# A change to a kernel

A Trainium2 kernel in raw Bass. Each change is traced through the code before it is run; then its result is given, and at the end why.

## The inputs

From the reference program:

~~~python
D_MODEL = 1024
BATCH = 1
SEQ = 512
DEPTH = 1
CHUNK = 64
N_MIXERS = 3
N_LAYERS_A = len(range(0, DEPTH, N_MIXERS))
N_LAYERS_B = len(range(1, DEPTH, N_MIXERS))
N_LAYERS_C = len(range(2, DEPTH, N_MIXERS))
RMS_EPS = 1e-6
D_FF = 4 * D_MODEL
CONV_W = 4
GDN_DK = 128
GDN_DV = 128
GDN_HEADS = D_MODEL // GDN_DK
GDN_QK = GDN_HEADS * GDN_DK
GDN_V = GDN_HEADS * GDN_DV
GDN_CONV_CH = 2 * GDN_QK + GDN_V
GDN_IN = GDN_CONV_CH + GDN_V + 2 * GDN_HEADS
S5_GROUP = 16
S5_GROUPS = D_MODEL // S5_GROUP
S5_STATE = 64
M2_INNER = 2 * D_MODEL
M2_HEAD_DIM = 64
M2_HEADS = M2_INNER // M2_HEAD_DIM
M2_GROUPS = 8
M2_HPG = M2_HEADS // M2_GROUPS
M2_STATE = 128
M2_BC = M2_GROUPS * M2_STATE
M2_CONV_CH = M2_INNER + 2 * M2_BC
M2_IN = M2_INNER + M2_CONV_CH + M2_HEADS
HEAD_DIM = 64
CONV_HEADS = 4
ATTN_HEADS = 8
SGU_HEADS = 4
CONV_W_2 = CONV_HEADS * HEAD_DIM
ATTN_W = ATTN_HEADS * HEAD_DIM
SGU_W = SGU_HEADS * HEAD_DIM
D_MIX = CONV_W_2 + ATTN_W + SGU_W
CONV_WIDTH = 3
def setup_inputs(seed=0):
    out = dict(first_inputs(seed))
    for name, value in second_inputs(seed + 1).items():
        if name != "x":
            out[name + "_2"] = value
    return out
def setup_inputs(seed=0):
    import zlib
    import numpy as np
    out = dict(_drawn_inputs(seed))
    spreads = {}
    factors = {'norm_mlp_g': 2.73,
     'gdn_o_norm_g': 3.709,
     'q_norm_g_2': 5.472,
     'k_norm_g_2': 7.43,
     'sgu_norm_g_2': 6.456,
     'sgu_b_2': 4.743,
     'norm3_g_2': 35.703}
    for name, (base, spread) in spreads.items():
        noise = np.random.default_rng([zlib.crc32(name.encode()), seed]).standard_normal(out[name].shape)
        drawn = base * np.exp(spread * noise) if base else spread * noise
        out[name] = __import__('jax').numpy.asarray(drawn.astype(out[name].dtype))
    for name, factor in factors.items():
        out[name] = (out[name] * factor).astype(out[name].dtype)
    return out
~~~

## The kernel

This version passes the check below. Parts that the changes do not touch are left out, as marked.

~~~python
from contextlib import ExitStack
import numpy as np
import concourse.bass as bass
from concourse import mybir
ACT = mybir.ActivationFunctionType
ALU = mybir.AluOpType
F32 = mybir.dt.float32
F32R = mybir.dt.float32r
P = 128
T = 512
D = 1024
KT = D // P
H = 8
C = T // P
EPS = 1e-6
# ... lines 16 to 21 left out
LN_EXP = "natural_log_exp_and_others"
# ... lines 23 to 44 left out
class Unit:
    def __init__(self, const, reg=0, per=0):
        if isinstance(reg, int):
            const, reg, per = const + reg * per, 0, 0
        assert per % 4 == 0
        self.const, self.reg, self.per = const, reg, per
    def plus(self, n):
        return Unit(self.const + n, self.reg, self.per)
    def number(self, n=0):
        return self.const + n if self.per == 0 else self.reg * self.per + (self.const + n)
    def half(self, n=0):
        return self.const // 2 + n if self.per == 0 else self.reg * (self.per // 2) + (self.const // 2 + n)
    def known_below(self, n):
        return self.per == 0 and self.const < n
def build(nc, a, out):
    ctx = ExitStack()
    with ctx:
# ... lines 62 to 77 left out
        work = sb("work", [P, 29 * T])
# ... lines 79 to 112 left out
        kcs, qc, vc, sq, dbeta = [W(0), W(14)], W(1), W(2), W(3), W(4)
# ... lines 114 to 121 left out
        S = W(28)[:, 0:P]
# ... lines 123 to 142 left out
        k_silu, q_silu, v_silu, g_silu = sem("k_silu"), sem("q_silu"), sem("v_silu"), sem("gate_silu")
        ksq_d, kap_d, lnk_d, sk_d = sem("k_squared"), sem("k_sums"), sem("k_ln"), sem("k_norm")
        ua_d, a_d, qsq_d, osum_d = (sem("decay_gap"), sem("decay_beta"), sem("q_squared"), sem("o_q_summed"))
        rhoc_d, tap3_d = sem("v_row_scale"), sem("first_taps")
        kk_d, qk_d, ktr_d, vtr_d = sem("kk_done"), sem("qk_done"), sem("k_transposed"), sem("v_transposed")
        dec_d, dm_d, eg_d = sem("decay_exp"), sem("decay_masked"), sem("eg_done")
# ... lines 149 to 234 left out
        def load_units(sp, first, last):
            with sp.Fori(first // 2, last // 2) as n:
# ... lines 237 to 244 left out
        def split_hi(act, u):
            act.wait_ge(w_in[u.const % 2], u.half(1) * 16)
            if not u.known_below(4):
                act.wait_ge(unit_done, slot_free(u))
            nc.scalar.activation(slot(u)[0][:], raw[u.const % 2][:], ACT.Copy).then_inc(hi_done, 1)
        def split_lo(dve, u):
            dve.wait_ge(hi_done, u.number(1))
            if not u.known_below(4):
                dve.wait_ge(unit_done, slot_free(u))
            hi, lo = slot(u)
            nc.vector.tensor_tensor(lo[:], raw[u.const % 2][:], hi[:].bitcast(F32), ALU.subtract).then_inc(lo_done, 1)
# ... lines 256 to 277 left out
        def run_unit(pe, u, mh, ml, gate=None, order=range(KT), freed=None):
            for _ in unit_steps(pe, u, mh, ml, gate, order, freed):
                pass
        @block.sync
        def _(sp):
# ... lines 283 to 349 left out
        def pe_qk(pe, j):
            kc = kcs[0]
            pe.wait_ge(q_silu, j + 1)
# ... lines 353 to 355 left out
            for c in range(C):
                last = nc.tensor.matmul(ch(ps[1], c), ch(kc, c), ch(qc, c), start=True, stop=True)
# ... lines 358 to 369 left out
        def x_group(pe, i, r, late, early):
# ... lines 371 to 380 left out
            if early:
# ... lines 382 to 402 left out
            if early:
# ... lines 404 to 410 left out
        def tx_group(pe, i, r, late, early):
# ... lines 412 to 414 left out
            if early or r < 2:
# ... lines 416 to 424 left out
            if early:
# ... lines 426 to 448 left out
            if early:
# ... lines 450 to 457 left out
        def pe_head_steps(pe, i):
            b = i - 1
            loop = not isinstance(i, int)
            early = loop or i < H
            past, ahead = loop or b > 0, loop or i + 1 < H
# ... lines 463 to 469 left out
            def x(r):
                return lambda: x_group(pe, i, r, True, early)
            def tx(r):
                def step():
                    tx_group(pe, i, r, True, early)
# ... lines 475 to 477 left out
            def w():
                pe.wait_ge(ttl_d, i * 3)
                if early:
# ... lines 481 to 483 left out
                    last = nc.tensor.matmul(ch(ps[1], c), ch(kb, c), ch(TT, c), start=True, stop=True)
                last.then_inc(w_d, 1)
                if ahead:
                    pe_ktr(pe, i + 1)
            def v(c):
                def step():
                    if c == 0:
                        pe.wait_ge(vb_d, i)
                    last = nc.tensor.matmul(ch(ps[3], c), ch(TT, c), ch(vb, c), start=True, stop=(c == 0))
                    if c > 0:
                        if c == 1:
                            pe.wait_ge(nw_d, i)
                        pe.wait_ge(s_d, b * 3 + c)
                        last = nc.tensor.matmul(ch(ps[3], c), ch(nw, c), S, start=False, stop=True)
                    last.then_inc(v_d, 1)
                    if c > 0:
                        if c == 1:
                            pe.wait_ge(qd_d, i)
                        nc.tensor.matmul(ch(ps[5], c), S, ch(qd, c), start=True, stop=False)
                    if c == 0 and ahead:
                        pe_kk(pe, i + 1)
                    if c == QK_AT_CHUNK and early:
                        pe_qk(pe, i)
                return step
            def os(c):
                def step():
                    pe.wait_ge(vn_d, b * 4 + c + 1)
                    if c == 0 and past:
                        pe.wait_ge(oln, b)
                        pe.wait_ge(o1_d, b)
                    if c < C - 1:
                        nc.tensor.matmul(ps[4][:, 0:P], ch(kd, c), ch(vn, c), start=True, stop=True).then_inc(su_d, 1)
                    last = nc.tensor.matmul(ch(ps[5], c), ch(vn, c), ch(qkd, c), start=(c == 0), stop=True)
                    if c == C - 1:
                        last.then_inc(o_d, 1)
                return step
            def norm():
                pe_norm(pe, b)
            return ([x(0), tx(0), vtr, x(1), tx(1), x(2), tx(2), w] + [s for c in range(C) for s in (v(c), os(c))]
                    + ([] if early else [norm]))
        def pe_first_steps(pe):
            def x(r):
                return lambda: x_group(pe, 0, r, False, True)
            def tx(r):
                def step():
                    tx_group(pe, 0, r, False, True)
                    if r == 0:
                        pe_ktr(pe, 1)
                        pe_kk(pe, 1)
# ... lines 533 to 541 stand in the diff
        def pe_out_steps(pe):
            pe.wait_ge(yl_d, H - 2)
            units = [unit_steps(pe, Unit(U_OUT1 + n), yh, yl) for n in range(5)]
            for unit in units[:2]:
                for _ in range(KT - 2):
                    next(unit)
                    yield
            pe.wait_ge(yl_d, H - 1)
            for unit in units[:2]:
                next(unit)
                yield
            pe.wait_ge(ttl_d, H * 3)
            for unit in units[2:]:
                if unit is units[4]:
                    pe.wait_ge(nw_d, H)
                for _ in range(KT - 1):
                    next(unit)
                    yield
            pe.wait_ge(yl_d, H)
            for unit in units:
                for _ in unit:
                    pass
            yield
        def pe_start(pe):
            def x_gate(k):
                pe.wait_ge(xl_done, k + 1)
            def units():
                for n in range(5):
                    yield from unit_steps(pe, Unit(n), xh, xl, x_gate if n == 0 else None)
            todo = units()
            gates = dict(zip((8, 12, 17, 21), pe_gate_steps(pe)))
            for n in range(5 * KT):
                if n in gates:
                    gates[n]()
                if n == KT:
                    pe.wait_ge(s_keep, 16)
                    pe.wait_ge(x_sq, KT - 1)
                    nc.tensor.matmul(ps[0][:], ones, accb, start=True, stop=True).then_inc(rs_mm, 1)
                if n == KK_FIRST_AT:
                    pe_ktr(pe, 0)
                    pe_kk(pe, 0)
                next(todo)
            for _ in todo:
                pass
            pe_qk(pe, 0)
        KK_FIRST_AT = 32
        def pe_period(pe, i, fill, steps, todo):
            for step, n in zip(steps, fill):
                step()
                for _ in range(n):
                    next(todo)
        def pe_gdn(pe):
# ... lines 594 to 599 left out
            for _ in range(FIRST_FILL[0]):
                next(todo)
            pe_period(pe, 1, FIRST_FILL[1:], pe_first_steps(pe) + pe_head_steps(pe, 1), todo)
            for _ in todo:
                pass
            with pe.Fori(2, H - 1) as i:
                todo = units(i)
                pe_period(pe, i, FILL, pe_head_steps(pe, i), todo)
                for _ in todo:
                    pass
            todo = units(H - 1)
            pe_period(pe, H - 1, SHORT_FILL, pe_head_steps(pe, H - 1), todo)
            for _ in todo:
                pass
            out_steps = pe_out_steps(pe)
            pe_period(pe, H, LAST_FILL, pe_head_steps(pe, H), out_steps)
            next(out_steps)
        def pe_mlp(pe, base, g, x0, first, freed=None):
            for n in range(KT):
                u = Unit(base + n, g, 16)
                if first and n == 0:
# ... lines 621 to 641 left out
        def pe_pair_steps(pe, i):
# ... lines 643 to 679 left out
            def attend():
# ... lines 681 to 684 left out
                for kb, (_, _, at) in enumerate(ZAT):
# ... lines 686 to 716 left out
        def pe_att(pe, i, head, project):
# ... lines 718 to 740 left out
            for at, step in enumerate(pe_pair_steps(pe, i)):
                step()
                for _ in range(ATT_FILL[at]):
                    next(todo)
# ... lines 745 to 747 left out
            for _ in todo:
                pass
        def pe_conv_sgu(pe):
# ... lines 751 to 760 left out
            for _ in range(KT // 2):
                next(last_unit)
# ... lines 763 to 772 left out
            for _ in last_unit:
                pass
# ... lines 775 to 789 left out
        def _(pool):
# ... lines 791 to 798 left out
        def _(pe):
# ... lines 800 to 814 left out
            for unit in firsts:
                for _ in range(4):
                    next(unit)
            for unit in firsts:
                for _ in unit:
                    pass
# ... lines 821 to 826 left out
        def act_rstd(act, n, src, dst, scale):
            act.wait_ge(rs_mm, n)
            nc.scalar.activation(dst, src, ACT.Ln, scale=scale, bias=EPS).then_inc(lnd, 1)
            act.wait_ge(lnd, n)
            nc.scalar.activation(dst, dst, ACT.Exp, scale=-0.5).then_inc(rst, 1)
        def act_gate_steps(act):
            def s1():
# ... lines 834 to 836 left out
                nc.scalar.activation(small[:, 64:96], small[:, 64:96], ACT.Exp, scale=-1.0).then_inc(g_act, 1)
                act.wait_ge(g_act, 3)
                nc.scalar.activation(small[:, 64:96], small[:, 64:96], ACT.Ln, bias=1.0).then_inc(g_act, 1)
                nc.scalar.activation(small[:, 128:160], small[:, 32:64], ACT.Exp, scale=-1.0).then_inc(g_act, 1)
# ... lines 841 to 849 left out
        def act_rows(act, i):
            for s, dst in ((0, grow), (1, brow)):
                src = rows[s][:, bass.ds(i, 1), :].rearrange("c a t -> (c a) t").partition_broadcast(P)
                act.dma_start(c3(dst), src).then_inc(rows_in, 16)
        def act_ksq(act, j):
            act.wait_ge(ktr_d, j + 1)
            if j > 0:
                act.wait_ge(kap_d, j * 3)
            if j > 1:
                act.wait_ge(kbkd_d, j - 1)
            nc.scalar.activation(ksq, ps[2][:], ACT.Square).then_inc(ksq_d, 1)
            nc.scalar.activation(ktoks[j % 2], ps[2][:], ACT.Copy).then_inc(ktok_d, 1)
        def act_decay(act, j):
            dec = decs[j % 2]
            act.wait_ge(rows_in, j * 32 + 32)
            if j > 1:
                act.wait_ge(qkd_d, j - 1)
            for c in range(C):
                ins = nc.scalar.activation(ch(dec, c), ch(grow, c), ACT.Relu, scale=-1.0, bias=tc(0, c, j))
            ins.then_inc(ua_d, 1)
            act.wait_ge(ua_d, j + 1)
            nc.scalar.activation(dec, dec, ACT.Exp, scale=-1.0).then_inc(dec_d, 1)
        def act_eg(act, j):
            if j > 1:
                act.wait_ge(qd_d, j - 1)
            nc.scalar.activation(egs[j % 2], grow, ACT.Exp).then_inc(eg_d, 1)
        def act_knorm(act, j):
            kap, sqk = kaps[j % 2], sqks[j % 2]
            act.wait_ge(kap_d, j * 3 + 3)
            if j > 1:
                act.wait_ge(bsk_d, j - 1)
            nc.scalar.activation(sqk, kap, ACT.Ln).then_inc(lnk_d, 1)
            act.wait_ge(lnk_d, j + 1)
            nc.scalar.activation(sqk, sqk, ACT.Exp, scale=0.5).then_inc(sk_d, 1)
        def act_osh(act, i):
            act.wait_ge(osum_d, i)
            if i > 1:
                act.wait_ge(oss_d, i - 1)
            nc.scalar.activation(osh, osq, ACT.Copy).then_inc(osh_d, 1)
        def act_onorm(act, i):
            act.wait_ge(oss_d, i)
            nc.scalar.activation(osq, ps[4][:], ACT.Ln, scale=1.0 / P, bias=EPS * EPS * P).then_inc(oln, 1)
            act.wait_ge(oln, i)
            nc.scalar.activation(osq, osq, ACT.Exp, scale=-0.5).then_inc(ors, 1)
        def act_tap(act, sec, j):
            u, at = unit_of(sec, j), conv_at(sec, j)
            act.wait_ge(evac[u.const % 2], u.half(1))
            if sec == 1 and j > 1:
                act.wait_ge(kk_d, j)
                act.wait_ge(k_kept, j - 1)
            if sec == 0 and j > 0:
                act.wait_ge(qk_d, j)
                act.wait_ge(qd_d, j)
            if sec == 2 and j > 0:
                act.wait_ge(vtr_d, j)
            buf = (qc, kcs[now(j)], vc)[sec]
            nc.scalar.activation(buf, xpad[:, 3:3 + T], ACT.Copy, scale=cwall[:, sec * TAPS + 3, j:j + 1]).then_inc(tap3_d, 1)
        def act_silu(act, sec, j):
            buf = (qc, kcs[now(j)], vc)[sec]
            act.wait_ge(conv_st, conv_at(sec, j) * 3 + 3)
            nc.scalar.activation(buf, buf, ACT.Silu).then_inc((q_silu, k_silu, v_silu)[sec], 1)
        def act_start(act):
            s1, s2, s3 = act_gate_steps(act)
            act.wait_ge(g_pe, 1)
            split_hi(act, Unit(3))
            s1()
            act_tap(act, 1, 0)
            s2()
            split_hi(act, Unit(4))
            s3()
            act_tap(act, 1, 1)
            act_silu(act, 1, 0)
            act.wait_ge(g_dma, 16)
            act_rows(act, 0)
            act_silu(act, 1, 1)
            act_tap(act, 0, 0)
            split_hi(act, Unit(5))
            act_silu(act, 0, 0)
            act.preload_act_table_set(LN_EXP)
# ... lines 929 to 934 stand in the diff
        def act_gdn(act, i):
            b = i - 1
            first = 4 * i + 2 if i < H else U_OUT1 + 2
            def xcopy():
                act.wait_ge(xg_d, 3 * i + 3)
                if b > 0:
                    act.wait_ge(txg_d, 3 * i)
                nc.scalar.activation(Xl[HD:], ps[0][HD:, 0:C * HD], ACT.Copy).then_inc(xs6_d, 1)
            def tcopy():
                act.wait_ge(tl_d, 2 * b + 1)
                if b > 0:
                    act.wait_ge(xg_d, 3 * i)
                else:
                    act.wait_ge(t_zero, 1)
                t64 = T64.rearrange("p (c t) -> p c t", c=C)
                for lo in (0, 32):
                    q = slice(lo, lo + 32)
                    ins = nc.scalar.activation(t64[q, :, q], Tis[0].rearrange("p (c t) -> p c t", c=C)[q], ACT.Copy)
                ins.then_inc(t64_d, 1)
            def vn_copy(c):
                act.wait_ge(v_d, b * 4 + c + 1)
                if c == 0:
                    act.wait_ge(rhoc_d, i)
                nc.scalar.activation(ch(vn, c), ch(ps[3], c), ACT.Copy, scale=rhoc[:, c:c + 1]).then_inc(vn_d, 1)
            def token_k():
                act.wait_ge(ktok_d, i)
                if b > 0:
                    act.wait_ge(w_d, b)
                    act.wait_ge(su_d, b * 3)
                for c in range(C):
                    if c < C - 1:
                        nc.scalar.activation(ch(kd, c), ch(ktoks[b % 2], c), ACT.Copy, scale=tc(3, c, b))
                    if c > 0:
                        ins = nc.scalar.activation(ch(kb, c), ch(ktoks[b % 2], c), ACT.Copy, scale=tc(2, c, b))
                ins.then_inc(kbkd_d, 1)
            def token_v():
                act.wait_ge(vtr_d, i)
                act.wait_ge(bsk_d, i)
                if b > 0:
                    act.wait_ge(v_d, b * 4)
                for c in range(C):
                    ins = nc.scalar.activation(ch(vb, c), ch(ps[3], c), ACT.Copy, scale=bsk[:, c:c + 1])
                ins.then_inc(vb_d, 1)
            def rows_of(j):
# ... lines 979 to 1044 stand in the diff
                act_yh(act, i)
        def act_yh(act, i):
            act.wait_ge(yb_d, i)
            nc.scalar.activation(yh[:, bass.ds(i - 1, 1), :], yb.unsqueeze(1), ACT.Copy).then_inc(yh_d, 1)
        def act_nw(act, i):
            act.wait_ge(w_d, i)
            if i > 1:
                act.wait_ge(v_d, (i - 1) * 4)
            nc.scalar.activation(nw[:, P:], ps[1][:, P:], ACT.Copy, scale=-1.0).then_inc(nw_d, 1)
        def act_gs(act, i):
            u = u_g(i - 1)
            if i > 1:
                act.wait_ge(yb_d, i - 1)
            act.wait_ge(evac[u.const % 2], u.half(1))
            nc.scalar.activation(gs, graw, ACT.Silu).then_inc(g_silu, 1)
        act_nrm = [KT]
        def act_norm_tile(act, m, b, half, gname):
            n = act_nrm[0]
            act_nrm[0] += 1
            act.wait_ge(evac[b], half)
            nc.scalar.activation(xh[:, m, :], h[:, m, :], ACT.Copy, scale=pc(gname, m)).then_inc(xh_done, 1)
            if n > KT:
                act.wait_ge(accs_t, n - KT)
            nc.scalar.activation(W(26), h[:, m, :], ACT.Square).then_inc(sqs, 1)
            if gname == "fn_g":
                if m > 0:
                    act.wait_ge(sums2, m)
                nc.scalar.activation(sq2, h[:, m, :], ACT.Square, scale=pc("fin_g", m)).then_inc(sqs2, 1)
        def act_mlp(act, base, g, first, last, gname):
            for n in range(KT):
                u = Unit(base + n, g, 16)
                split_hi(act, u.plus(2))
                if first and n == 0:
                    act_rstd(act, 2 if base == U_FF1 else 3, ps[0][:], rstd, 1.0 / D)
                cnt = hid_count(base, g) + n
                act.wait_ge(evac[u.const % 2], u.half(1))
                if not isinstance(cnt, int) or cnt > 0:
                    act.wait_ge(yl_done, cnt)
                nc.scalar.activation(hs, hr, ACT.Square).then_inc(hid_sq, 1)
                act.wait_ge(hid_sq, cnt + 1)
                nc.scalar.activation(yh[:, n, :], hs, ACT.Copy).then_inc(hid_h, 1)
            for n in range(KT):
                u = Unit(base + KT + n, g, 16)
                if exists(u.plus(2)):
                    split_hi(act, u.plus(2))
                if last and base == U_FF1 and n == KT - 1:
                    act.wait_ge(p_in, 16)
                    act.wait_ge(y_free, 1)
                    nc.scalar.activation(ph, praw, ACT.Copy).then_inc(p_hi, 1)
# ... lines 1094 to 1096 left out
        def act_rsqrt(act, buf, src, scale, summed, summed_n, ln_sem, rs_sem, n):
            act.wait_ge(summed, summed_n)
            nc.scalar.activation(buf, src, ACT.Ln, scale=scale, bias=EPS).then_inc(ln_sem, 1)
            act.wait_ge(ln_sem, n)
            nc.scalar.activation(buf, buf, ACT.Exp, scale=-0.5).then_inc(rs_sem, 1)
        def act_proj(act, n):
            u = U_PLE + n
            split_hi(act, Unit(u + 2))
# ... lines 1105 to 1115 left out
        def act_att(act, i, head, project):
# ... lines 1117 to 1119 left out
            def hi(n):
                split_hi(act, Unit(U_ATT + n + 2, i, 4))
            def soft(n):
# ... lines 1123 to 1128 left out
                nc.scalar.activation(az[n], az[n], ACT.Exp, scale=-1.0).then_inc(ez_d, 1)
# ... lines 1130 to 1141 left out
            def square(n):
# ... lines 1143 to 1146 left out
                nc.scalar.activation((qs, ks)[n], (qr, kr)[n], ACT.Square).then_inc(qk_sq, 1)
# ... lines 1148 to 1198 left out
        def act_conv_sgu(act):
# ... lines 1200 to 1203 left out
            for t in range(2):
                act.wait_ge(gelu_d, 3 + t)
                nc.scalar.activation((qs, ks)[t], ch5(uv, 2 + t), ACT.Square).then_inc(sg_sq, 1)
            split_hi(act, Unit(U_CONV + 6))
            act.preload_act_table_set(LN_EXP)
# ... lines 1209 to 1214 left out
            split_hi(act, Unit(U_CONV + 7))
# ... lines 1216 to 1220 left out
        def act_final(act):
            act_rstd(act, 4, ps[0][:], rstd, 1.0 / D)
            for n in range(KT):
                u = Unit(U_GATE + n)
                if exists(u.plus(2)):
                    split_hi(act, u.plus(2))
# ... lines 1227 to 1229 left out
        def _(act):
            act.preload_act_table_set(LN_EXP)
            split_hi(act, Unit(0))
            act.wait_ge(s_par, 16)
            for k in range(KT):
                if k % 2 == 0:
                    act.wait_ge(s_x[k // 2], 16)
                nc.scalar.activation(xh[:, k, :], h[:, k, :], ACT.Copy, scale=pc("mix_g", k)).then_inc(xh_done, 1)
            act.wait_ge(s_wab, 16)
            nc.scalar.activation(wh[3][:, 0:P], W(21)[:, 0:P], ACT.Copy).then_inc(g_act, 1)
            split_hi(act, Unit(1))
            for k in range(KT):
                nc.scalar.activation(W(11 + k), h[:, k, :], ACT.Square).then_inc(sqs, 1)
            split_hi(act, Unit(2))
# ... lines 1244 to 1247 left out
            for n in range(KT):
                u = Unit(U_OUT1 + n)
                for ahead in OUT_AHEAD[n]:
                    split_hi(act, u.plus(ahead))
# ... lines 1252 to 1262 left out
            for n in range(KT):
                u = Unit(U_OUT2 + n)
                split_hi(act, u.plus(2))
# ... lines 1266 to 1309 left out
        def dve_taps(dve, sec, j):
            buf, at = (qc, kcs[now(j)], vc)[sec], conv_at(sec, j)
            dve.wait_ge(tap3_d, at + 1)
            for n, t in enumerate((2, 1, 0)):
                if n > 0:
                    dve.wait_ge(conv_st, at * 3 + n)
                nc.vector.scalar_tensor_tensor(out=buf, in0=xpad[:, t:t + T], scalar=cwall[:, sec * TAPS + t, j:j + 1], in1=buf,
                                               op0=ALU.mult, op1=ALU.add).then_inc(conv_st, 1)
                yield
        def dve_take_head(dve, sec, j):
            u, at = unit_of(sec, j), conv_at(sec, j)
            dve.wait_ge(unit_done, u.number(1))
            if at > 0:
                dve.wait_ge(conv_st, 3 * at)
                dve.wait_ge(tap3_d, at)
            nc.vector.tensor_tensor(xpad[:, 3:3 + T], acc[u.const % 2][:], xrstd, ALU.mult).then_inc(evac[u.const % 2], 1)
        def dve_gate(dve, j):
            u = u_g(j)
            dve.wait_ge(unit_done, u.number(1))
            if j > 0:
                dve.wait_ge(g_silu, j)
            nc.vector.tensor_tensor(graw, acc[u.const % 2][:], xrstd, ALU.mult).then_inc(evac[u.const % 2], 1)
        def dve_beta(dve, j):
            dec = decs[j % 2]
            dve.wait_ge(dec_d, j + 1)
            if j > 0:
                dve.wait_ge(lt_d, j)
            nc.vector.tensor_tensor(dbeta, dec, brow, ALU.mult).then_inc(a_d, 1)
            dve.wait_ge(a_d, j + 1)
            nc.vector.tensor_tensor(c3(dec), c3(dec), over_chunks(tri), ALU.mult).then_inc(dm_d, 1)
        def dve_knorm(dve, j):
            kap, rho = kaps[j % 2], rhos[j % 2]
            dve.wait_ge(ksq_d, j + 1)
            if j > 1:
                dve.wait_ge(lnk_d, j - 1)
                dve.wait_ge(rhoc_d, j - 1)
            nc.vector.tensor_reduce(kap, c3(ksq), mybir.AxisListType.X, ALU.add).then_inc(kap_d, 1)
            dve.wait_ge(kap_d, j * 3 + 1)
            nc.vector.tensor_scalar(kap, kap, EPS, None, ALU.add).then_inc(kap_d, 1)
            dve.wait_ge(kap_d, j * 3 + 2)
            nc.vector.reciprocal(rho, kap).then_inc(kap_d, 1)
        def dve_lt(dve, j):
            Lt, rho = Lts[now(j)], rhos[j % 2]
            dve.wait_ge(kk_d, j + 1)
            dve.wait_ge(a_d, j + 1)
            dve.wait_ge(kap_d, j * 3 + 3)
            if j > 1:
                dve.wait_ge(xg_d, 3 * j)
                dve.wait_ge(l_kept, j - 1)
            for c in range(C):
                ins = nc.vector.scalar_tensor_tensor(out=ch(Lt, c), in0=ch(kk_bank(j), c), scalar=rho[:, c:c + 1],
                                                     in1=ch(dbeta, c), op0=ALU.mult, op1=ALU.mult)
            ins.then_inc(lt_d, 1)
# ... lines 1363 to 1384 left out
        def dve_masks(dve, i, r, late, early):
            dve.wait_ge(xg_d, 3 * i + r + 1)
            if late and r == 0:
                if i > 1:
                    dve.wait_ge(txg_d, 3 * i)
                ins = nc.vector.tensor_tensor(packed(Xl, 4), chunk_halves(ps[0][:, 0:P], 4, 0), level_mask(4), ALU.mult)
            elif late and r == 1:
                dve.wait_ge(txg_d, 3 * i + 1)
                ins = nc.vector.tensor_scalar(Xl[:, 0:P], ps[0][:, 0:P], -1.0, None, ALU.mult)
            if early:
                ins = nc.vector.tensor_tensor(packed(Xe, r + 1), chunk_halves(ps[2][:, 0:P], r + 1, 0),
                                              level_mask(r + 1), ALU.mult)
            ins.then_inc(xsg_d, 1)
        def dve_updates(dve, i, r, late, early):
            b, e = i - 1, i
            dve.wait_ge(txg_d, 3 * i + r + 1)
            if late and r == 0:
                half = chunk_halves(Tis[0], 4, 0)
                nc.vector.tensor_tensor(half, packed(ps[1], 4), half, ALU.add).then_inc(tl_d, 1)
            elif late and r == 1:
                one, two = slice(0, 32), slice(32, HD)
                dst = T64.rearrange("p (c t) -> p c t", c=C)[two, :, one]
                nc.vector.tensor_copy(dst, ps[1][two, 0:P].rearrange("p (c t) -> p c t", c=C)).then_inc(tl_d, 1)
                for lo in (0, HD):
                    dst = c3(TT)[lo:lo + 32, :, lo + 32:lo + HD]
                    ins = nc.vector.transpose(dst, ps[1][lo + 32:lo + HD, 0:P].rearrange("p (c t) -> p c t", c=C))
                ins.then_inc(ttl_d, 1)
            elif late:
                dst = c3(TT)[0:HD, :, HD:]
                src = ps[2][0:HD, 0:C * HD].rearrange("p (c t) -> p c t", c=C)
                nc.vector.tensor_scalar(dst, src, -1.0, None, ALU.mult).then_inc(ttl_d, 1)
            if early:
                Ti = Tis[now(e)]
                to = 0 if r == 2 else now(e)
                if to != now(e):
                    dve.wait_ge(t64_d, e)
                    dve.wait_ge(ttl_d, 3 * b + 1)
                    dve.wait_ge(te_d, 4 * e + 3)
                    nc.vector.tensor_copy(chunk_halves(Tis[0], 3, 1), chunk_halves(Ti, 3, 1)).then_inc(ti_over, 1)
                    dve.wait_ge(ti_over, e)
                nc.vector.tensor_tensor(chunk_halves(Tis[to], r + 1, 0), packed(ps[1][:, 2 * P:], r + 1),
                                        chunk_halves(Ti, r + 1, 0), ALU.add).then_inc(te_d, 1)
                dve.wait_ge(te_d, 4 * e + r + 2)
                nc.vector.transpose(Tts[to], Tis[to]).then_inc(tte_d, 1)
            if late and r == 0:
                dve.wait_ge(tl_d, 2 * b + 1)
                if b == 0:
                    dve.wait_ge(t_zero, 1)
                else:
                    dve.wait_ge(v_d, 4 * b)
                for lo in range(0, P, 32):
                    q = slice(lo, lo + 32)
                    ins = nc.vector.transpose(diagonal(TT, q), Tis[0].rearrange("p (c t) -> p c t", c=C)[q])
                ins.then_inc(ttl_d, 1)
# ... lines 1439 to 1444 left out
        def dve_start(dve):
            s1, s2a, s2b, s2c, s3 = dve_gate_steps(dve)
            taps = dve_taps(dve, 1, 0)
            s1()
            dve_take_head(dve, 1, 0)
            s2a()
            next(taps)
            s2b()
            next(taps)
            s2c()
            next(taps)
            s3()
            split_lo(dve, Unit(3))
            dve_take_head(dve, 1, 1)
            for _ in dve_taps(dve, 1, 1):
                pass
            split_lo(dve, Unit(4))
            dve_take_head(dve, 0, 0)
            for _ in dve_taps(dve, 0, 0):
                pass
            dve_knorm(dve, 0)
            split_lo(dve, Unit(5))
            dve_beta(dve, 0)
            dve.wait_ge(s_cst, 16)
            dve_lt(dve, 0)
            dve_take_head(dve, 2, 0)
            dve_pairs(dve, 0)
            dve_ti(dve, 0)
        def dve_gdn(dve, i):
            b, early = i - 1, i < H
            first = 4 * i + 2 if i < H else U_OUT1 + 2
            def scales():
                if b > 0:
                    dve.wait_ge(vn_d, b * 4)
                nc.vector.tensor_copy(rhoc, rhos[b % 2]).then_inc(rhoc_d, 1)
                dve.wait_ge(sk_d, i)
                if b > 0:
                    dve.wait_ge(vb_d, b)
                nc.vector.tensor_tensor(bsk.unsqueeze(2), sqks[b % 2].unsqueeze(2), tab5[:, C:2 * C, b:b + 1],
                                        ALU.mult).then_inc(bsk_d, 1)
            def state(c):
                dve.wait_ge(su_d, b * 3 + c + 1)
                if c == 0:
                    nc.vector.tensor_copy(S, ps[4][:, 0:P]).then_inc(s_d, 1)
                else:
                    dve.wait_ge(s_d, b * 3 + c)
                    nc.vector.scalar_tensor_tensor(out=S, in0=S, scalar=tc(4, c, b), in1=ps[4][:, 0:P],
                                                   op0=ALU.mult, op1=ALU.add).then_inc(s_d, 1)
            if i == 1:
                dve_qkd(dve, 0)
                v_taps = dve_taps(dve, 2, 0)
                dve_masks(dve, 0, 0, False, True)
                dve_gate(dve, 0)
                next(v_taps)
                dve_updates(dve, 0, 0, False, True)
                next(v_taps)
                dve_masks(dve, 0, 1, False, True)
                next(v_taps)
                dve_updates(dve, 0, 1, False, True)
                split_lo(dve, Unit(first))
                dve_masks(dve, 0, 2, False, True)
                dve_knorm(dve, 1)
                dve_beta(dve, 1)
                dve_updates(dve, 0, 2, False, True)
                dve_lt(dve, 1)
                dve_pairs(dve, 1)
                dve_ti(dve, 1)
                scales()
# ... lines 1513 to 1572 stand in the diff
                dve.wait_ge(oss_d, i - 1)
            nc.vector.tensor_tensor(osl, osq, osh.bitcast(F32), ALU.subtract).then_inc(osl_d, 1)
        def dve_osum(dve, i):
            dve.wait_ge(osq_d, i)
            dve.wait_ge(qsq_d, i)
            nc.vector.tensor_tensor(osq, osq, sq, ALU.add).then_inc(osum_d, 1)
        def dve_o1(dve, i):
            dve.wait_ge(ors, i)
            nc.vector.tensor_tensor(yb, ps[5][:], osq, ALU.mult).then_inc(o1_d, 1)
        def dve_yb(dve, i):
            dve.wait_ge(o1_d, i)
            dve.wait_ge(g_silu, i)
            nc.vector.scalar_tensor_tensor(out=yb, in0=yb, scalar=pc("onorm_g"), in1=gs, op0=ALU.mult,
                                           op1=ALU.mult).then_inc(yb_d, 1)
        def dve_yl(dve, i):
            b = i - 1
            dve.wait_ge(yh_d, i)
            nc.vector.tensor_tensor(yl[:, bass.ds(b, 1), :], yb.unsqueeze(1),
                                    yh[:, bass.ds(b, 1), :].bitcast(F32), ALU.subtract).then_inc(yl_d, 1)
        tile_n = [KT]
        def dve_stream_tile(dve, m, u, gname):
            dve_stream_add(dve, m, u)
            if gname is not None:
                dve_stream_norm(dve, m, gname)
        def dve_stream_add(dve, m, u):
            b = u.const % 2
            dve.wait_ge(unit_done, u.number(1))
            nc.vector.tensor_tensor(h[:, m, :], accumulator(u)[:], h[:, m, :], ALU.add).then_inc(evac[b], 1)
        def dve_stream_norm(dve, m, gname):
            n = tile_n[0]
            tile_n[0] += 1
            dve.wait_ge(xh_done, n + 1)
            nc.vector.scalar_tensor_tensor(out=xl[:, m, :], in0=h[:, m, :], scalar=pc(gname, m),
                                           in1=xh[:, m, :].bitcast(F32), op0=ALU.mult, op1=ALU.subtract).then_inc(xl_done, 1)
            dve.wait_ge(sqs, n + 1)
            if m == 0:
                ins = nc.vector.tensor_copy(accb, W(26))
            else:
                dve.wait_ge(accs_t, n - KT)
                ins = nc.vector.tensor_tensor(accb, accb, W(26), ALU.add)
            ins.then_inc(accs_t, 1)
            if gname == "fn_g":
                dve.wait_ge(sqs2, m + 1)
                if m == 0:
                    ins = nc.vector.tensor_copy(sum2, sq2)
                else:
                    dve.wait_ge(sums2, m)
                    ins = nc.vector.tensor_tensor(sum2, sum2, sq2, ALU.add)
                ins.then_inc(sums2, 1)
        def dve_mlp(dve, base, g, first, last, gname):
            for n in range(KT):
                u = Unit(base + n, g, 16)
                b = u.const % 2
                split_lo(dve, u.plus(2))
                cnt = hid_count(base, g) + n
                dve.wait_ge(unit_done, u.number(1))
                if first and n == 0:
# ... lines 1630 to 1636 left out
            for n in range(KT):
                u = Unit(base + KT + n, g, 16)
                if exists(u.plus(2)):
                    split_lo(dve, u.plus(2))
# ... lines 1641 to 1648 left out
        def dve_att(dve, i, head, project):
# ... lines 1650 to 1652 left out
            def lo(n):
                split_lo(dve, Unit(U_ATT + n + 2, i, 4))
# ... lines 1655 to 1706 left out
            if not head:
                split_lo(dve, Unit(U_PLE + 2))
                split_lo(dve, Unit(U_PLE + 3))
# ... lines 1710 to 1781 left out
        def dve_conv_sgu(dve):
# ... lines 1783 to 1793 left out
            split_lo(dve, Unit(U_CONV + 6))
# ... lines 1795 to 1802 left out
            split_lo(dve, Unit(U_CONV + 7))
# ... lines 1804 to 1810 left out
        def dve_final(dve):
# ... lines 1812 to 1818 left out
            for n in range(KT):
                u = Unit(U_GATE + n)
                if exists(u.plus(2)):
                    split_lo(dve, u.plus(2))
# ... lines 1823 to 1826 left out
        def _(dve):
            nc.vector.memset(xpad[:, 0:3], 0.0).then_inc(zp, 1)
            split_lo(dve, Unit(0))
# ... lines 1830 to 1836 left out
            split_lo(dve, Unit(1))
# ... lines 1838 to 1846 left out
            split_lo(dve, Unit(2))
# ... lines 1848 to 1855 left out
            dve_osum(dve, H)
            dve_osl(dve, H)
            dve_o1(dve, H)
            dve_yb(dve, H)
            dve_yl(dve, H)
            for n in range(KT):
# ... lines 1862 to 1865 left out
                for ahead in OUT_AHEAD[n]:
                    split_lo(dve, u.plus(ahead))
# ... lines 1868 to 1878 left out
            for n in range(KT):
                u = Unit(U_OUT2 + n)
                split_lo(dve, u.plus(2))
# ... lines 1882 to 1955 left out
~~~

## The check

Each version is built for the chip and then run in the instruction-level simulator with its race detector on. The run must end, and the outputs must be finite and agree with the reference within bounds. A version can fail by a data race, a semaphore race, a deadlock, NaN or inf, wrong values, a read of memory that it has not written, or a refusal by the build. The simulator fills memory that was never written with NaN and refuses most reads of bytes that still belong to an earlier tile.

## Change 1, to the kernel above

~~~diff
--- before.py
+++ after.py
@@ -533,9 +533,9 @@
                 return step
             return [x(0), tx(0), x(1), tx(1), x(2), tx(2)]
         QK_AT_CHUNK = 3
-        FILL = [2, 2, 0, 2, 2, 2, 2, 3, 2, 2, 2, 2, 2, 2, 2, 3]
+        FILL = [3, 3, 0, 3, 3, 3, 3, 2, 1, 2, 1, 2, 1, 2, 1, 2]
         FIRST_FILL = [2, 1, 1, 1, 1, 1, 1] + [2, 2, 0, 1, 2, 1, 2, 1, 2, 1, 2, 1, 2, 1, 2, 2]
-        SHORT_FILL = [2, 2, 0, 1, 2, 1, 2, 2, 1, 2, 1, 2, 1, 2, 1, 2]
+        SHORT_FILL = [2, 2, 0, 2, 2, 2, 2, 2, 1, 2, 1, 1, 1, 1, 1, 2]
         LAST_FILL = [1, 2, 0, 1, 2, 1, 2, 1, 1, 1, 2, 1, 2, 1, 2, 5, 10]
         OUT_AHEAD = ((5,), (5,), (5,), (5,), (), (), (), (2,))
         assert sum(FILL) == sum(FIRST_FILL) == 4 * KT and sum(SHORT_FILL) == 3 * KT and sum(LAST_FILL) == 5 * (KT - 1)
@@ -929,6 +929,9 @@
             act_ksq(act, 0)
             act_decay(act, 0)
             act_eg(act, 0)
+            act.wait_ge(a_d, 1)
+            act.wait_ge(eg_d, 1)
+            act_rows(act, 1)
             act_tap(act, 2, 0)
             act.wait_ge(s_keep, 16)
             nc.scalar.activation(ones_r, ones, ACT.Copy).then_inc(ones_d, 1)
@@ -979,66 +982,69 @@
                 act.wait_ge(a_d, j)
                 act.wait_ge(eg_d, j)
                 act_rows(act, j)
+            def head_sq():
+                act.wait_ge(q_silu, i)
+                if b > 0:
+                    act.wait_ge(osum_d, b)
+                nc.scalar.activation(sq, qc, ACT.Square, scale=EPS ** 0.5 * P).then_inc(qsq_d, 1)
+            ahead, early = i + 1 < H, i < H
+            if b > 0:
+                act_osh(act, b)
             split_hi(act, Unit(first))
             if i == 1:
-                rows_of(1)
                 act_ksq(act, 1)
                 act_knorm(act, 0)
                 act_decay(act, 1)
                 act_eg(act, 1)
                 act_silu(act, 2, 0)
                 act.preload_act_table_set(LN_EXP)
-            if i + 1 < H:
-                rows_of(i + 1)
+                rows_of(2)
             token_k()
-            act.wait_ge(q_silu, i)
-            if b > 0:
-                act.wait_ge(osum_d, b)
-            nc.scalar.activation(sq, qc, ACT.Square, scale=EPS ** 0.5 * P).then_inc(qsq_d, 1)
-            if b > 0:
-                act_osh(act, b)
             tcopy()
             token_v()
+            if ahead:
+                act_decay(act, i + 1)
+                act_eg(act, i + 1)
+            if early:
+                act_knorm(act, i)
+            if ahead:
+                act_tap(act, 1, i + 1)
             split_hi(act, Unit(first + 1))
             if b > 0:
                 act_onorm(act, b)
-            if i + 1 < H:
-                act_tap(act, 1, i + 1)
             xcopy()
+            if ahead:
+                act_silu(act, 1, i + 1)
+                act_ksq(act, i + 1)
+            act_gs(act, i)
+            if early:
+                act_tap(act, 0, i)
+            split_hi(act, Unit(first + 2))
+            act_nw(act, i)
+            if early:
+                act_silu(act, 0, i)
+            else:
+                act.preload_act_table_set(LN_EXP)
+            vn_copy(0)
+            head_sq()
             if b > 0:
                 act_yh(act, b)
-            if i + 1 < H:
-                act_decay(act, i + 1)
-                act_eg(act, i + 1)
-            if i < H:
-                act_knorm(act, i)
-            if i + 1 < H:
-                act_silu(act, 1, i + 1)
-            act_nw(act, i)
-            split_hi(act, Unit(first + 2))
-            if i + 1 < H:
-                act_ksq(act, i + 1)
-            vn_copy(0)
-            act_gs(act, i)
-            if i < H:
-                act_tap(act, 0, i)
-            else:
-                act.preload_act_table_set(LN_EXP)
             vn_copy(1)
-            if i < H:
-                act_silu(act, 0, i)
+            if early:
+                split_hi(act, Unit(first + 3))
             vn_copy(2)
-            if i < H:
-                split_hi(act, Unit(first + 3))
+            if early:
                 act_tap(act, 2, i)
             vn_copy(3)
-            if i < H:
-                act_silu(act, 2, i)
-                act.preload_act_table_set(LN_EXP)
             act.wait_ge(o_d, i)
             if b > 0:
                 act.wait_ge(o1_d, b)
             nc.scalar.activation(osq, ps[5][:], ACT.Square).then_inc(osq_d, 1)
+            if early:
+                act_silu(act, 2, i)
+                act.preload_act_table_set(LN_EXP)
+            if i + 2 < H:
+                rows_of(i + 2)
             if i == H:
                 act_osh(act, i)
                 act_onorm(act, i)
@@ -1513,60 +1519,57 @@
             else:
                 dve_qkd(dve, b)
                 scales()
+            ahead = i + 1 < H
+            if b > 0:
+                dve_osum(dve, b)
             dve_masks(dve, i, 0, True, early)
             if i > 1:
+                dve_gate(dve, b)
                 split_lo(dve, Unit(first))
             dve_updates(dve, i, 0, True, early)
-            if i > 1:
-                dve_gate(dve, b)
-            dve_masks(dve, i, 1, True, early)
             if b > 0:
-                dve_osum(dve, b)
+                dve_osl(dve, b)
             dve.wait_ge(eg_d, i)
             nc.vector.tensor_tensor(qd[:, P:], qc[:, P:], egs[b % 2][:, P:], ALU.mult).then_inc(qd_d, 1)
-            if b > 0:
-                dve_osl(dve, b)
+            dve_masks(dve, i, 1, True, early)
+            if ahead:
+                dve_take_head(dve, 1, i + 1)
+            split_lo(dve, Unit(first + 1))
             dve_updates(dve, i, 1, True, early)
-            split_lo(dve, Unit(first + 1))
+            if ahead:
+                for _ in dve_taps(dve, 1, i + 1):
+                    pass
             if early:
                 dve_masks(dve, i, 2, True, early)
-            if i + 1 < H:
-                dve_take_head(dve, 1, i + 1)
-            dve_updates(dve, i, 2, True, early)
             if b > 0:
                 dve_o1(dve, b)
-            if i + 1 < H:
-                for _ in dve_taps(dve, 1, i + 1):
-                    pass
-            if b > 0:
                 dve_yb(dve, b)
-            if i + 1 < H:
-                dve_beta(dve, i + 1)
-            split_lo(dve, Unit(first + 2))
-            if b > 0:
-                dve_yl(dve, b)
-            if i + 1 < H:
-                dve_knorm(dve, i + 1)
-                dve_lt(dve, i + 1)
-            state(0)
+            dve_updates(dve, i, 2, True, early)
             if early:
                 dve_take_head(dve, 0, i)
-            if i + 1 < H:
+            if ahead:
+                dve_knorm(dve, i + 1)
+            if early:
+                for _ in dve_taps(dve, 0, i):
+                    pass
+            split_lo(dve, Unit(first + 2))
+            state(0)
+            if ahead:
+                dve_beta(dve, i + 1)
+                dve_lt(dve, i + 1)
+            state(1)
+            if early:
+                dve_take_head(dve, 2, i)
+                split_lo(dve, Unit(first + 3))
+            state(2)
+            if ahead:
                 dve_pairs(dve, i + 1)
                 dve_ti(dve, i + 1)
             if early:
-                q_taps = dve_taps(dve, 0, i)
-                next(q_taps)
-            state(1)
-            if early:
-                next(q_taps)
-                next(q_taps)
-                split_lo(dve, Unit(first + 3))
-            state(2)
-            if early:
-                dve_take_head(dve, 2, i)
                 for _ in dve_taps(dve, 2, i):
                     pass
+            if b > 0:
+                dve_yl(dve, b)
         def dve_osl(dve, i):
             dve.wait_ge(osh_d, i)
             if i > 1:
~~~

### Trace

1. The hunks in order:
   - Hunk 1 changes `FILL` and `SHORT_FILL`, which set how many unit steps PE issues after each head step. `LAST_FILL` and `FIRST_FILL` stay.
   - Hunk 2 adds `act_rows(act, 1)` in `act_start`, behind waits on `a_d` and `eg_d`. It touches `grow`, `brow` and `rows_in`.
   - Hunk 3 reorders `act_gdn`. `rows_of(i + 2)` goes to the end; decay, eg, knorm and the k tap move ahead of `split_hi(first+1)`; silu, ksq, gs and the q tap come before `vn_copy(0)`; `head_sq` and `act_yh` come after it.
   - Hunk 4 reorders `dve_gdn`. osum, gate, osl and qd come earlier; the k head's take and taps surround `updates` r=1; o1 and yb come before `updates` r=2; the q taps come before `state(0)`; beta and lt sit between the states; `dve_yl(dve, b)` becomes the last line.

2. Assertions. `FILL`: 3+3+0+3+3+3+3 = 18, and 2+1+2+1+2+1+2+1+2 = 14, giving 32 = 4*8. `SHORT_FILL`: 2+2+0+2+2+2+2+2 = 14, and 1+2+1+1+1+1+1+2 = 10, giving 24 = 3*8. `LAST_FILL` still sums to 35 = 5*7. The assertion holds.

3. Row DMAs. Rows 0 give `rows_in` 32. `act_decay(0)` waits 32 before rows 1 are issued, and the new waits `a_d` 1 and `eg_d` 1 cover the readers of `brow` and `grow`. At i=1, `act_decay(1)` waits 64 and then `rows_of(2)` runs. The end of i=1 issues rows 3, after `act_decay(2)` waited 96. The last is i=5, rows 7. No two sets are in flight at one wait. `a_d` 1 comes from `dve_beta(dve, 0)`, whose predecessors in `dve_start` need only ACT work issued earlier (`split_hi(Unit(5))`, tap 0, ksq 0, decay 0). No cycle arises here.

4. Middle head, i=3, units 13 to 16 (k4, q3, v3, g3). The new cumulative fill is x0 3, tx0 6, vtr 6, x1 9, tx1 12, x2 15, tx2 18, w 20, v0 21, os0 23, v1 24, os1 26, and so on to 32. DVE takes k4 after `masks` r=1. Unit 13 finishes at step 8, and PE reaches step 9 right after x1. ACT reaches `act_tap(act, 1, 4)` after osh, token_k, tcopy, token_v, decay, eg and knorm. Their waits (`osum_d`, `tl_d`, `vtr_d`, `qd_d`) are served by DVE and PE work before that point. `k_kept` 3 comes from the Pool block, whose lines are left out, so its internal order stays unknown.

5. Can `dve_o1` before `updates` r=2 block PE? It needs `ors`, from `act_onorm`, which precedes `xcopy` on ACT in both versions. Any norm matmul that `xcopy` needed before is still ahead of it, and osl now comes earlier. `act_gs` waits `yb_d` i-1, which DVE gives before `updates` r=2. `dve_knorm(i+1)` needs `ksq_d`, hence the transposes in PE's `w`. These need `k_silu` i+2 and `ttl_d` 3i, both supplied earlier. That chain runs forward.

6. States in head 3: `state(0)` needs os0, which needs `vn_copy(0)`. ACT issues that after `act_silu(0, 3)`, and DVE runs the q taps before `state(0)`. `dve_lt(4)` needs `kk_d` 5 from v0. v3 is taken after `state(1)`; unit 15 is complete at step 24, after v1. Head 7 with `SHORT_FILL`: q7 is done at 8, v7 at 16, before os0's fill ends at 17. No stall shows.

7. Buffer `yb`: `act_yh(b)` and `dve_yl(b)` read it late, and the next `dve_o1` writes it in the next head. `dve_yl` waits `yh_d`, so ACT's read is done by then, and yl itself precedes o1 in the DVE stream with many waited operations between. This part is ordered; the remaining question is who consumes `yl_d`.

8. Consumers of `yl_d`: `pe_out_steps` is interleaved with head 8 by `pe_period(pe, H, LAST_FILL, ...)`. It starts with `pe.wait_ge(yl_d, H - 2)`, i.e. 6. `yl_d` counts one per `dve_yl`. `dve_yl(dve, b)` with b=6 is the end of DVE head 7, so this wait is met.

9. Next, the two first units yield `KT - 2` = 6 times each, 12 yields. The 13th `next` executes `pe.wait_ge(yl_d, H - 1)`, i.e. 7. The seventh increment comes from b=7, which is DVE head i=8.
   Cumulative `LAST_FILL`, with the 17 steps of head 8 (not early, so norm is appended): x0 1, tx0 3, vtr 3, x1 4, tx1 6, x2 7, tx2 9, w 10, v0 11, os0 12, v1 14. The 13th next is issued in the fill after v1, before step os1.

10. DVE in head 8 (`ahead` and `early` both False) after `updates` r=2: `split_lo(first + 2)`, `state(0)`, `state(1)`, `state(2)`, and only then `dve_yl(dve, 7)`. `state(1)` waits `su_d` b*3+c+1 = 7*3+2 = 23. The increments of `su_d` come from the `os` steps: 21 from heads 1 to 7, the 22nd from os0 and the 23rd from os1 of head 8.

11. PE therefore waits on `yl_d` >= 7 ahead of os1. DVE waits on `su_d` >= 23, which only os1 gives, ahead of the instruction that makes `yl_d` 7. Could another line raise either? `dve_yl(dve, H)` comes after `dve_gdn` and would itself lie behind. `yh_d` is not the obstacle: `act_yh(act, 7)` follows `vn_copy(0)`, which is satisfied. In the old order, `dve_yl` stood before `state(0)`, so `yl_d` 7 did not depend on os1. Both engines run their streams in program order, so the cycle closes on every schedule.

12. Remaining places: `preload_act_table_set(LN_EXP)` still comes after the last Silu of each head and before the next Ln or Exp; all operands stay in the forms used before. The unseen Pool order could add another stall.

13. Weighing: no certain fault was found in heads 1 to 7 or in the row loads. In head 8, the unchanged `LAST_FILL` demands `yl_d` 7 between v1 and os1, while the moved `dve_yl` sits behind `state(1)` and `state(2)`. The forecast is a deadlock between PE and DVE, certain on any timing.

Verdict before the run: it deadlocks (chance of passing: 3 in 100).

### Result

The version failed with a data race.

~~~text
RaceCondition: Single-core race (core 0)
READ(work) without proper synchronization with prior op WRITE(work) which is Activation instruction #98, but this READ is only synchronized with Activation instructions through #95.
Prior Instruction I-5682 : ACT Activation wait:S[conv_steps]>=18 out=[dt.float32@work_set+512:[[14848, 128], [1, 512]]] in=[dt.float32@work_set+512:[[14848, 128], [1, 512]], 0, 1, 0] func=ActivationFunctionType.Silu  update:S[q_silu]++1
Current Instruction I-5687 : ACT Activation wait:S[q_silu]>=1 out=[dt.float32@work_set+1536:[[14848, 128], [1, 512]]] in=[dt.float32@work_set+512:[[14848, 128], [1, 512]], 0, 0.128, 0] func=ActivationFunctionType.Square  update:S[q_squared]++1
~~~

## Trying a fix

I-5682 is head 1's q Silu: its `conv_steps` 18 fits sixth place, after k0, k1, q0, v0, k2. It gives `q_silu` 2. I-5687 is `head_sq`'s Square, waiting only for 1, head 0's Silu. Both name work_set+512, `qc`; the check orders the Square only through Activation #95, not #98. Change 1 put `head_sq()` after `act_silu(act, 0, i)`, so head 0's q is already overwritten. Waiting for 2 would square the wrong head. The Square must precede `act_tap(act, 0, i)`; its old place between `token_k` and `tcopy` needs no new wait, as `act_osh` already has `osum_d`. Separately, steps 9 to 11 hold: PE needs `yl_d` 7 before os1, while `dve_yl(dve, 7)` follows `state(1)`. It must precede `state(1)`.

~~~diff
--- before.py
+++ after.py
@@ -1001,4 +1001,5 @@
                 rows_of(2)
             token_k()
+            head_sq()
             tcopy()
             token_v()
@@ -1027,5 +1028,4 @@
                 act.preload_act_table_set(LN_EXP)
             vn_copy(0)
-            head_sq()
             if b > 0:
                 act_yh(act, b)
@@ -1558,4 +1558,6 @@
                 dve_beta(dve, i + 1)
                 dve_lt(dve, i + 1)
+            if b > 0:
+                dve_yl(dve, b)
             state(1)
             if early:
@@ -1569,6 +1571,4 @@
                 for _ in dve_taps(dve, 2, i):
                     pass
-            if b > 0:
-                dve_yl(dve, b)
         def dve_osl(dve, i):
             dve.wait_ge(osh_d, i)
~~~

The Square again reads the old `qc`, and `xcopy` and later waits stand between it and the q tap. `dve_yl` itself waits only for `act_yh`, which follows `vn_copy(0)` and thus v0, and `state(0)` before it needs only os0, so `yl_d` 7 no longer depends on os1. Counts and totals stay. The main risk is a further race or stall through left-out Pool or PE lines, first exposed now; the printed chains all run forward, so a pass is favoured. Chance of passing: 77 in 100.

The patched version passed the check.

The pass confirms that the two moves together clear the race and leave no stall in the simulator; the patched version was not run on a chip. The patch cures the fault. It gives up the late places of `head_sq()`, behind `vn_copy(0)`, and of `dve_yl(dve, b)`, as the last line of the head. The `dve_yl` hunks were not run alone, so the deadlock rests on the code's counts.

## Why change 1 failed

The rule comes from the message and the code's counts: a wait for at least a count protects a read only while that count still covers the buffer's last writer. Before the change the Square stood ahead of the next q tap and Silu in ACT's program order, with the wait of `xcopy` and later waits between.

A chip would be harmed: by program order ScalarE's strict FIFO makes it square the wrong head's q for i from 1 to 7. Whether the read could also be stale is less clear. The Trainium skill warns in its VectorE page that queue order does not make a same-engine read-after-write safe, but `vn_copy(0)` stands between here.

The second fault, by the code's counts, has its own rule: an increment must not stand behind a wait that only work after its own consumer can meet.

The trace in hindsight. No step visited the moved `head_sq()`. Step 1 listed it, step 6 walked past `act_silu(0, 3)` just before it, and step 12 closed the rest with "all operands stay in the forms used before". It was assumed that an unchanged wait still names the right writer.

`act_tap` for `sec == 0` waits `evac`, `qk_d` and `qd_d` but never `qsq_d`, and in change 1 the Square is issued behind the tap, so no wait in it holds the tap back for the Square. Step 13's "no certain fault was found in heads 1 to 7" is what the message refutes: the race is in head 1, long before head 8.

The PE and DVE cycle of steps 9 to 11 recounts correctly: the 13th `next` falls after v1, `state(1)` needs `su_d` 23, and only os1 gives it. The failing run stopped at the race before it could reach head 8. The patched version lacks the cycle, since `dve_yl(dve, b)` now precedes `state(1)`, and `act_yh` follows `vn_copy(0)`, which needs nothing from os1.

To carry over. When a read of a buffer reused each head is moved within one engine's stream, check whether it crosses the next head's writes to that buffer, and whether its wait count still names the last writer.
